# A change to a kernel

A Trainium2 kernel in raw Bass. Each change is traced through the code before it is run; then its result is given, and at the end why.

## The inputs

From the reference program:

~~~python
D_MODEL = 1024
BATCH = 1
SEQ = 256
DEPTH = 1
GRID_W = 64
CTX_LEN = 256
HEAD_DIM = 64
N_Q_HEADS = 8
N_KV_HEADS = 2
Q_PER_KV = N_Q_HEADS // N_KV_HEADS
ATTN_WIDTH = N_Q_HEADS * HEAD_DIM
KV_WIDTH = N_KV_HEADS * HEAD_DIM
WINDOW = 128
BLOCK = 128
ROPE_BASE = 10000.0
ROPE_PAIRS = HEAD_DIM // 4
CONV_WIDTH = D_MODEL // 2
CONV_K = 3
PEER_HEADS = 8
PEER_KEY_DIM = 256
PEER_N_KEYS = 128
PEER_N_EXPERTS = PEER_N_KEYS * PEER_N_KEYS
PEER_TOPK = 16
PEER_CHUNK = 128
N_MOD = 6
EPS = 1e-6
NEG_INF = -1e30
PROJ_SIZES = (ATTN_WIDTH, KV_WIDTH, KV_WIDTH, CONV_WIDTH, CONV_WIDTH, CONV_WIDTH, D_MODEL, D_MODEL)
PROJ_WIDTH = sum(PROJ_SIZES)
PROJ_SPLITS = tuple(int(s) for s in np.cumsum(PROJ_SIZES)[:-1])
KV_START = ATTN_WIDTH
KV_END = ATTN_WIDTH + 2 * KV_WIDTH
DEPTH_2 = 2
N_HEADS = 16
N_KV_HEADS_2 = 4
ROT_DIM = HEAD_DIM // 4
ROPE_THETA = 500000.0
MOBA_BLOCK = 256
MOBA_TOPK = 3
MOBA_QCHUNK = 32
D_FF = 2816
CONV_W = 3
N_A = DEPTH_2 // 2
N_B = DEPTH_2 - N_A
def setup_inputs(seed=0):
    out = dict(first_inputs(seed))
    for name, value in second_inputs(seed + 1).items():
        if name != "x":
            out[name + "_2"] = value
    return out
def setup_inputs(seed=0):
    import zlib
    import numpy as np
    out = dict(_drawn_inputs(seed))
    spreads = {}
    factors = {'attn_sink': 8.0,
     'attn_norm_2': 8.0,
     'kv_norm_2': 8.0,
     'sinks_b_2': 61.225,
     'ffn_norm_2': 4.712,
     'conv_b_2': 8.0,
     'final_norm_2': 8.316}
    for name, (base, spread) in spreads.items():
        noise = np.random.default_rng([zlib.crc32(name.encode()), seed]).standard_normal(out[name].shape)
        drawn = base * np.exp(spread * noise) if base else spread * noise
        out[name] = jnp.asarray(drawn.astype(out[name].dtype))
    for name, factor in factors.items():
        out[name] = (out[name] * factor).astype(out[name].dtype)
    return out
~~~

## The kernel

This version passes the check below. Parts that the changes do not touch are left out, as marked.

~~~python
from contextlib import ExitStack
import numpy as np
import concourse.bass as bass
from concourse import mybir
F32 = mybir.dt.float32
F32R = mybir.dt.float32r
U32 = mybir.dt.uint32
I32 = mybir.dt.int32
ALU = mybir.AluOpType
ACT = mybir.ActivationFunctionType
AX = mybir.AxisListType
P = 128
T = 256
TB = T // P
D = 1024
KT = D // P
# ... lines 17 to 42 left out
SLOTS = 3
CHUNK = 2048
WIDE = 256
# ... lines 46 to 84 left out
def shape_constants():
    c = np.zeros((P, C_END), np.float32)
    c[:, C_IDENT:C_IDENT + P] = np.eye(P)
    for m in range(P):
        d, base = m % HD, m - m % HD
        quarter, half = HD // 4, HD // 2
        first = (d % half) < quarter
# ... lines 92 to 118 left out
        self.eng, self.sem, self.n = eng, sem, 0
        self.before = 0
# ... lines 121 to 134 left out
def build(nc, a, out):
    ctx = ExitStack()
    with ctx:
        def sb(name, shape, dt=F32):
            return ctx.enter_context(nc.sbuf_tensor(name, shape, dt))
        def sem(name):
            return ctx.enter_context(nc.semaphore(name))
# ... lines 142 to 159 left out
        (wlow,) = over(("wlow", [P, SLOTS, CHUNK], F32R))
        wring = sb("wring", [P, SLOTS, CHUNK])
        head_sc, hits = over(("head_sc", [P, TB, PEER_HEADS, 2 * N_KEYS], F32), ("hits", [P, 2, TOPK, TOPK], F32))
        whigh = sb("whigh", [P, SLOTS, CHUNK], F32R)
        g_high, g_low = over(("g_high", [P, FF_TILES, T], F32R), ("g_low", [P, FF_TILES, T], F32R))
        _, c_high, c_low = over(("before_c", [P, 40 * T], F32), ("c_high", [P, KT, T], F32R),
                                ("c_low", [P, KT, T], F32R))
        _, f_high, f_low = over(("before_f", [P, 44 * T], F32), ("f_high", [P, KT, T], F32R),
# ... lines 168 to 172 left out
        a_high, a_low = over(("a_high", [P, KT, T], F32R), ("a_low", [P, KT, T], F32R))
# ... lines 174 to 205 left out
        banks = ctx.enter_context(nc.psum_tensor("banks", [P, 8, 512], F32))
# ... lines 207 to 218 left out
        v2 = arena[:, 2 * KT * T:3 * KT * T].rearrange("p (b n) -> p b n", b=TB)
# ... lines 220 to 228 left out
        mod_sum = spare[:, 0:len(MODS_DVE) * 2 * WIDE].rearrange("p (n s w) -> p n s w", n=len(MODS_DVE), s=2)
# ... lines 230 to 238 left out
        peer_acc = hT[:, :, :].rearrange("p (b k) t -> p b (k t)", b=TB)
# ... lines 240 to 264 left out
        w_rounded, w_split = sem("w_rounded"), sem("w_split")
# ... lines 266 to 286 left out
        dot_ready, gelu_ready, share_ready = sem("dot_ready"), sem("gelu_ready"), sem("share_ready")
        coef_ready, diag_ready = sem("coef_ready"), sem("diag_ready")
        acc_ready, acc_turned, acc_read = sem("acc_ready"), sem("acc_turned"), sem("acc_read")
# ... lines 290 to 296 stand in the diff
        silu_ready, ff_ready = sem("silu_ready"), sem("ff_ready")
        down_made, fall_made = sem("down_made"), sem("fall_made")
        final_rows_in, x_rows_made = sem("final_rows_in"), sem("x_rows_made")
# ... lines 300 to 304 left out
        def mask(first, blocks):
            return const[:, C_MASK + first * P:C_MASK + (first + blocks) * P]
# ... lines 307 to 310 left out
        FIRST_SLOT = 10
        def attention_plan(which):
            heads, each = ((HEADS_1, 2), (HEADS_2, 4), (HEADS_2, 4))[which]
# ... lines 314 to 322 stand in the diff
                                 half=half, last=first + each == 8 * half + 8)
                        group_count[0] += 1
                        g["mask"] = (mask(4 * qb, 4), mask(1 - qb, 1 + qb), mask(9 - qb, 1 + qb))[which]
                        g["bank"] = 6 + qb
                        g["sink0"] = (8 * half, None, 8 + 8 * half)[which]
                        plan["groups"].append(g)
            if which == 0:
                plan.update(q=q1, k=lambda h: kdup1[:, h // 4, :], v=v1, vcol=lambda h: (h // 4) * HD, o=o1)
            elif which == 1:
# ... lines 332 to 334 left out
            groups = plan["groups"]
            def number_quads(g):
                g["quads"] = []
                for _ in range(len(g["heads"]) * g["blocks"] // 4):
                    g["quads"].append((quad_count[0], quad_count[1]))
                    quad_count[0] += 1
                    quad_count[1] += 1
            def number_finish(g):
# ... lines 343 to 349 stand in the diff
                if slot - BACK in plan["at"] and plan["at"][slot - BACK]["last"]:
                    number_finish(plan["at"][slot - BACK])
                if slot - TURN in plan["at"]:
                    number_quads(plan["at"][slot - TURN])
            return plan
        plans = [attention_plan(n) for n in range(3)]
        every_group = [g for plan in plans for g in plan["groups"]]
# ... lines 357 to 360 left out
        def sinks_before(g):
            return sum(f["last"] and f["sink0"] is not None for f in every_group[:g["n"]])
        def exps_before(g):
            return sum(len(f["heads"]) for f in every_group[:g["n"]])
        def norm_bank(norm):
            return banks[:, (4, 5, 4, 6, 7, 6, 6, 6)[norm], 0:T]
        def normed(norm, tiles=KT):
            return norm * KT // 2 + (tiles + 1) // 2
# ... lines 369 to 375 stand in the diff
        fills = [0] * SLOTS
        splits = 0
        def add(src, used, kts=KT, split=True):
            nonlocal splits
            slot = len_of_ring[0] % SLOTS
            len_of_ring[0] += 1
            c = dict(src=src, used=used, slot=slot, kts=kts, landed=16 * (fills[slot] + 1))
            fills[slot] += 1
            if split:
                c["split"] = splits
                splits += 1
            chunks.append(c)
            return c
# ... lines 389 to 391 left out
        for i in in_order:
            in_chunks.append(add(chunk_of(a["w_in"], W_IN_CHUNKS[i]), (proj_made, i) if i else (kv_made, 2)))
        in_chunks[0:2] = in_chunks[1], in_chunks[0]
        out_chunks = [add(chunk_of(w, i), (mix_made, 4 * b + 2 * i + 2), kts=4)
                      for b, w in enumerate((a["w_attn_out"], a["w_conv_out"])) for i in range(2)]
        mix_chunks = [add(chunk_of(a["w_mix_out"], i), (mix_made, 9 + i)) for i in range(4)]
        pq_chunks = [add(chunk_of(a["peer_w_q"], i), (pq_made, i + 1), split=False) for i in range(8)]
        proj2_chunks, wo_chunks, ffn_plan = [], [], []
        for l in range(LAYERS):
            if l == 0:
                srcs = [chunk_of(a["w_qkv_a_2"], i) for i in range(12)]
            else:
                srcs = ([chunk_of(a["w_kv_b_2"], 0)] + [chunk_of(a["w_q_b_2"], i) for i in range(3)] +
# ... lines 405 to 412 stand in the diff
            value = add(chunk_of(a["w_up_2"], up0 + FF_STEPS), (value_made, l * FF_STEPS + 1))
            slots = [gate["slot"], value["slot"], len_of_ring[0] % SLOTS]
            ffn_plan.append(dict(slots=slots, fills=[fills[slots[0]] - 1, fills[slots[1]] - 1, fills[slots[2]]],
                                 split=first))
# ... lines 417 to 421 left out
        to_split = [c for c in chunks if "split" in c]
        def half_views(slot, kts, tensor):
            v = tensor[:, slot, :].rearrange("p (k n) -> p k n", k=kts)
            if kts == 2:
                return [v[:, j, :] for j in range(2)]
            n = CHUNK // kts // 2
            return [v[:, :, j * n:(j + 1) * n] for j in range(2)]
        def ffn_split(l, kind, i, last=False):
            base = 2 * ffn_plan[l]["split"]
# ... lines 431 to 435 left out
        def _(sp):
            held = [None] * SLOTS
            def load(slot, src, used):
                if held[slot] is not None:
# ... lines 440 to 442 left out
            def load_mod(i):
                sp.dma_start(mod_early[i].rearrange("p k n -> p (k n)"), chunk_of(a["w_mod"], i)).then_inc(mod_in[i], 16)
# ... lines 445 to 457 left out
            for l in range(LAYERS + 1):
                while at < len(chunks):
                    c = chunks[at]
                    if c is in_chunks[5]:
                        sp.wait_ge(h_ready, normed(1))
                        sp.dma_start(cT[:, :, :].rearrange("p k t -> p (k t)"), a["peer_sub_keys"]).then_inc(keys_in, 16)
                    if c is proj2_chunks[0][0]:
# ... lines 465 to 467 left out
                    if l < LAYERS and c["used"][0] is value_made:
# ... lines 469 to 472 left out
                def ffn_up(i):
                    for s, made in ((0, gate_made), (1, value_made)):
                        cols = a["w_up_2"][bass.ds(i * P + (2 * l + s) * FF_STEPS * P, P), :]
                        load(slots[s], cols, (made, i + (f0 + 1)))
                def ffn_down(i, slot=slots[2]):
                    rows = a["w_down_2"][bass.ds(i * P + l * FF_STEPS * P, P), :]
# ... lines 479 to 489 left out
            for b in range(TB):
                sp.wait_ge(out_half, 2 * (b + 1))
                sp.dma_start(out[0, b * P:(b + 1) * P, :], tok_a[:, b, :]).then_inc(out_stored, 16)
            sp.wait_ge(out_stored, 16 * TB)
        @block.tensor
        def _(pe):
            high_low = ((a_high, a_low), (c_high, c_low), (f_high, f_low))
            def passes(dst, w, x, k, first, last, w_moves=False):
                (wh, wl), (xh, xl) = w, x
                for n, (l, r) in enumerate(((wh, xh), (wh, xl), (wl, xh))):
# ... lines 500 to 503 left out
            def tile_pair(bank, c, operand, coming=None, only=(0, 1), columns=0):
                for j in only:
                    if columns % 2 == 0:
                        half = j if c["kts"] == KT else columns // 2
                        if j == 0 or c["kts"] == KT:
                            pe.wait_ge(w_split, 2 * c["split"] + half + 1)
# ... lines 510 to 529 left out
            def token_major(dst, c, operand, tb, lo, width):
                for k in range(KT):
                    mm = passes(dst, tuple((lambda k, t=t: t[:, c["slot"], :].rearrange("p (k n) -> p k n", k=KT)
                                            [:, k, lo:lo + width]) for t in (whigh, wlow)),
# ... lines 534 to 547 left out
            def scale_columns(which):
                pe.wait_ge(scale_ready, which + 1)
                for b in range(TB):
# ... lines 551 to 560 left out
            def mod_chunk(p):
                pe.wait_ge(mod_in[MODS_PE[p]], 16)
                for k in range(KT):
                    mm = nc.tensor.matmul(banks[0:2, p % 2, WIDE:2 * WIDE], csil[:, k, :], mod_early[MODS_PE[p]][:, k, :],
# ... lines 565 to 570 left out
            def mod_columns(n):
                pe.wait_ge(mod_added, n + 1)
                for j in range(2):
                    t = 2 * MODS_DVE[n] + j
                    for which in range(2):
                        mm = nc.tensor.matmul(banks[:, 7, 2 * t + which:2 * t + which + 1],
                                              mod_sum[:, n, which, j * P:(j + 1) * P], ones[:, 0:1], start=True,
# ... lines 578 to 589 left out
            def key_value(j, half):
                c = in_chunks[0]
                wh, wl = (t[:, c["slot"], :].rearrange("p (k n) -> p k n", k=KT)[:, :, half * P:(half + 1) * P]
                          for t in (whigh, wlow))
                pe.wait_ge(w_split, 2 * c["split"] + half + 1)
# ... lines 595 to 602 left out
            def score(plan, g):
# ... lines 604 to 606 left out
                if plan["which"] > 0:
                    pe.wait_ge(roped2, (None, 5, 10)[plan["which"]] + g["first"] // 4)
                width = g["blocks"] * P
                each = len(g["heads"]) // 2
                for j, h in enumerate(g["heads"]):
                    base = (h % 2) * HD
                    at = (j % each) * width
                    mm = nc.tensor.matmul(banks[:, 2 + j // each, at:at + width],
                                          plan["q"][base:base + HD, h // 2, g["qb"] * P:(g["qb"] + 1) * P],
                                          plan["k"](h)[base:base + HD, 0:width], start=True, stop=True)
                mm.then_inc(score_made, 1)
            def bank_of(quad):
                if quad >= 2:
# ... lines 620 to 625 stand in the diff
                        at = 4 * n + b
                        if at % g["blocks"] == 0:
                            pe.wait_ge(exp_ready, exps_before(g) + at // g["blocks"] + 1)
# ... lines 629 to 631 left out
            def weigh(plan, g):
                blocks = g["blocks"]
                if g["first"] % 8 == 0 and g["finish_before"] is not None:
# ... lines 635 to 640 stand in the diff
                        at = 4 * n + b
                        h = g["heads"][at // blocks]
                        kb = at % blocks
# ... lines 644 to 648 left out
            def turn_heads(g):
                pe.wait_ge(o_scaled, g["finish"] + 1)
                bank = bank_of(g["finish_quad"])
                for t in range(4):
                    mm = nc.tensor.transpose(banks[:, bank, t * P:(t + 1) * P], tmp[:, g["qb"], t * P:(t + 1) * P],
                                             ident)
                mm.then_inc(quad_turned, 1)
            def attention_slot(plan, slot):
# ... lines 657 to 659 left out
                if slot - WEIGH in at:
                    weigh(plan, at[slot - WEIGH])
                if slot - TURN in at:
# ... lines 663 to 680 stand in the diff
                if slot == 2:
                    for which in range(2):
                        key_value(which, 0)
                        key_value(which, 1)
                if i < 16:
                    if j == 0 and i >= 2:
                        pe.wait_ge(proj_read, i - 1)
                    mm = tile_pair(i % 2, in_chunks[i + 1], high_low[0], (h_ready, 0) if slot == 0 else None, only=(j,))
# ... lines 689 to 708 left out
                if slot == FIRST_SLOT:
# ... lines 710 to 715 left out
            for n, c in enumerate(out_chunks):
# ... lines 717 to 727 left out
            for i, c in enumerate(mix_chunks):
# ... lines 729 to 733 left out
            def key_scores(h):
# ... lines 735 to 737 left out
                for b in range(TB):
# ... lines 739 to 766 left out
            def turn_back(b):
# ... lines 768 to 770 left out
                for g in range(2):
                    for j in range(4):
# ... lines 773 to 775 left out
                        else:
                            nc.tensor.matmul(banks[:, g, j * P:(j + 1) * P], part, ident, start=(j == 0), stop=False,
                                             skip_group_check=True)
                    if b == 0:
                        mm.then_inc(acc_turned, 1)
            def row_by_features(n):
                for g in range(2):
                    for j in range(4):
                        at = D + (4 * g + j) * P
                        mm = nc.tensor.matmul(banks[:, g, j * P:(j + 1) * P], ring[n % RING][:, at:at + P],
                                              diag[:, n % DIAGS, :], start=False, stop=(n == ROWS - 1),
                                              skip_group_check=True)
# ... lines 788 to 815 left out
            for l in range(LAYERS):
                pending = []
                def rotate():
# ... lines 819 to 823 left out
                    if r >= 2:
                        pe.wait_ge(roped2, r - 1)
# ... lines 826 to 830 left out
                def project(n, j):
# ... lines 832 to 836 left out
                    if l == 1:
                        norm = {("k", 0): 4, ("q", 0): 5}.get((kind, c))
# ... lines 839 to 841 left out
                    if kind == "v":
                        if j == 0:
                            pe.wait_ge(w_split, 2 * chunk["split"] + 2)
                            if c == 0:
                                scale_columns(l)
                        mm = token_major(banks[:, m % 2, j * WIDE:(j + 1) * WIDE], chunk, operand, j, 0, WIDE)
                    else:
                        mm = tile_pair(m % 2, chunk, operand,
                                       (h_ready, normed(norm, 0)) if norm and j == 0 else None, only=(j,))
# ... lines 851 to 853 left out
                    if norm is not None and norm != 5:
# ... lines 855 to 858 left out
                    if kind != "v":
                        pending.append(m)
                    m += 1
                plan, chunks2 = plans[1 + l], len(proj2[l])
                for slot in range(plan["slots"]):
                    n, j = divmod(slot, 2)
                    if n < chunks2:
# ... lines 866 to 877 stand in the diff
                    if 0 <= early < 3:
                        pe.wait_ge(o_ready, 4 + 4 * l)
# ... lines 880 to 891 stand in the diff
                        if not (first and l == 0):
                            pe.wait_ge(taken, i + f0)
                        for j in range(2):
                            pe.wait_ge(w_split, ffn_split(l, ("gate", "value")[s], i) + (j + 1))
                            wh, wl = (t[:, slots[s], :].rearrange("p (k n) -> p k n", k=KT)[:, :, j * P:(j + 1) * P]
                                      for t in (whigh, wlow))
                            for k in range(KT):
                                if first and s == 0 and j == 0 and k % 2 == 0:
# ... lines 900 to 905 left out
                        if first and s == 0:
                            norm_sum()
                def down_pair(i, kk, last):
                    pe.wait_ge(w_split, ffn_split(l, "down", i, last) + (kk + 1))
                    weights = (t[:, slots[0 if last else 2], :].rearrange("p (k n) -> p k n", k=2)[:, kk, :]
                               for t in (whigh, wlow))
                    return tuple(weights), tuple(t[:, bass.ds(i * 2 + kk, 1), :].rearrange("p a t -> p (a t)")
                                                 for t in (g_high, g_low))
                def ffn_down(i, first=False, last=False):
                    pe.wait_ge(ff_ready, i + (f0 + 1))
                    for kk in range(2):
                        (wh, wl), (gh, gl) = down_pair(i, kk, last)
                        for t in range(KT):
                            for n, (w, g) in enumerate(((wh, gh), (wh, gl), (wl, gh))):
                                mm = nc.tensor.matmul(banks[:, t // 2, (t % 2) * T:(t % 2 + 1) * T],
                                                      w[:, t * P:(t + 1) * P], g,
                                                      start=(first and t % 2 == 0 and kk == 0 and n == 0),
                                                      stop=(last and kk == 1 and n == 2), skip_group_check=True)
                    mm.then_inc(down_made, 1)
                def ffn_down_banks(i):
                    pe.wait_ge(ff_ready, i + (f0 + 1))
                    halves = [down_pair(i, kk, True) for kk in range(2)]
                    for t in range(KT):
                        for kk, ((wh, wl), (gh, gl)) in enumerate(halves):
                            for n, (w, g) in enumerate(((wh, gh), (wh, gl), (wl, gh))):
                                mm = nc.tensor.matmul(banks[:, t // 2, (t % 2) * T:(t % 2 + 1) * T],
                                                      w[:, t * P:(t + 1) * P], g, start=False,
                                                      stop=(kk == 1 and n == 2), skip_group_check=True)
                        if t % 2:
                            mm.then_inc(fall_made if t < KT - 1 else down_made, 1)
                def x_by_rows():
                    for b in range(TB):
                        for k in range(KT):
                            nc.tensor.matmul(banks[:, 2 * b + k // 4, (k % 4) * P:(k % 4 + 1) * P],
                                             xT[:, k, b * P:(b + 1) * P], ident, start=(k % 4 == 0), stop=False,
                                             skip_group_check=True)
                def down_rows(i, b, kk, last):
                    (wh, wl), (gh, gl) = down_pair(i, kk, last)
                    for g, w in ((gh, wh), (gh, wl), (gl, wh)):
                        for half in range(2):
                            mm = nc.tensor.matmul(banks[:, 2 * b + half, :], g[:, b * P:(b + 1) * P],
                                                  w[:, half * 512:(half + 1) * 512], start=False,
                                                  stop=(last and kk == 1), skip_group_check=True)
                    return mm
                def ffn_down_rows(i, last=False):
                    pe.wait_ge(ff_ready, i + (f0 + 1))
                    if last:
                        for b in range(TB):
                            for kk in range(2):
                                mm = down_rows(i, b, kk, last)
                            mm.then_inc(x_rows_made, 1)
                        return
                    for kk in range(2):
                        for b in range(TB):
                            mm = down_rows(i, b, kk, last)
# ... lines 961 to 977 left out
        def _(act):
# ... lines 979 to 987 left out
            def round_weights(slot, kts, landed_value, only=(0, 1)):
# ... lines 989 to 991 left out
                for j in only:
                    copy(half_views(slot, kts, whigh)[j], half_views(slot, kts, wring)[j]).then_inc(w_rounded, 1)
# ... lines 994 to 1021 left out
            def columns_out(which):
                act.wait_ge(rcol_made, which + 1)
                copy(rcol, banks[:, 7, 0:TB]).then_inc(rcol_read, 1)
            def rows_out(i):
# ... lines 1026 to 1028 left out
                copy(mod_row[:, i % 2, :], banks[0:2, i % 2, WIDE:2 * WIDE]).then_inc(mod_row_read, 1)
# ... lines 1030 to 1045 left out
            def shift(dst, count, group, which, high=None):
                for k in range(KT):
# ... lines 1048 to 1050 left out
                    ins.then_inc(shifted_x if high is not None else shifted, 1)
# ... lines 1052 to 1142 left out
            for g in range(4):
                if g < 2:
                    round_next()
                if g >= 2:
                    for j in (2 * g - 4, 2 * g - 3):
                        act.wait_ge(merge_made, j + 1)
                        pair = slice(2 * j, 2 * j + 2)
                        copy(a_high[:, pair, :], merged[:, pair, :]).then_inc(merge_rounded, 1)
# ... lines 1151 to 1154 left out
            def scores_out(h):
                act.wait_ge(ps_made, h + 1)
                copy(head_sc[:, :, h, :], banks[:, 4 + h % 2, :].rearrange("p (b n) -> p b n", b=TB)).then_inc(ps_read, 1)
# ... lines 1158 to 1212 left out
            for l in range(LAYERS):
                if l == 0:
                    act.wait_ge(gain_ready, 1)
                    round_gained(4, gain2, a_high)
# ... lines 1217 to 1229 left out
                else:
                    query = next(split_next)
                    round_gained(12, vcol[:, V_KVN:V_KVN + KT], f_high, range(3))
                    round_weights(query["slot"], KT, query["landed"], only=(0,))
                    round_gained(12, vcol[:, V_KVN:V_KVN + KT], f_high, (3,))
                    round_weights(query["slot"], KT, query["landed"], only=(1,))
                    square(xT, x_part, 12)
                    round_gained(12, vcol[:, V_ATTN + KT:V_ATTN + 2 * KT], a_high)
                    sqrt(6)
                    round_next()
                def projected(n):
# ... lines 1241 to 1246 left out
                    if kind == "v":
                        for b in range(TB):
                            ins = nc.scalar.activation(v2[:, b, c * WIDE:(c + 1) * WIDE],
                                                       banks[:, m % 2, b * WIDE:(b + 1) * WIDE], ACT.Copy,
                                                       scale=rcol[:, b:b + 1])
                        ins.then_inc(proj2_read, 1)
                    else:
                        if r >= 2:
                            act.wait_ge(roped2, r - 1)
# ... lines 1256 to 1258 left out
                plan, chunks2 = plans[1 + l], len(proj2[l])
                for slot in range(plan["slots"]):
# ... lines 1261 to 1267 stand in the diff
                    if j == 1 and n < chunks2:
                        round_next()
                for _ in range(2):
# ... lines 1271 to 1274 left out
                round_weights(value["slot"], KT, value["landed"], only=(0,))
                round_gained(*to_ffn, (3,))
                round_weights(value["slot"], KT, value["landed"], only=(1,))
# ... lines 1278 to 1282 left out
                def begin(i, s, first):
                    taken, begun = ((gate_taken, gate_begun), (value_taken, value_begun))[s]
                    if not first:
# ... lines 1286 to 1294 left out
                def ffn(i, first=False, last=False):
                    begin(i, 0, first)
# ... lines 1297 to 1300 left out
                    begin(i, 1, first)
# ... lines 1302 to 1310 left out
                ffn(0, first=(l == 0))
# ... lines 1312 to 1316 left out
            for b in range(TB):
# ... lines 1318 to 1334 left out
        def _(pool):
            for n, tile in enumerate(DOT_TILES):
# ... lines 1337 to 1354 left out
            pool.wait_ge(wo_made, 4 * LAYERS)
            pool.dma_start(final_rows, a["final_rows"]).then_inc(final_rows_in, 16)
        @block.vector
        def _(dve):
# ... lines 1359 to 1362 left out
            def angles():
# ... lines 1364 to 1377 left out
                V.tensor_scalar(tmp[:, 0, T:2 * T], turns, -1.0, float(np.pi / 2), ALU.mult, ALU.add).then_inc(angles_ready, 1)
            split_next = iter(to_split)
            def low_weights(slot, kts, count, only=(0, 1)):
                for j, (w, high, low) in enumerate(zip(*(half_views(slot, kts, t) for t in (wring, whigh, wlow)))):
# ... lines 1382 to 1384 left out
                    V.tensor_tensor(low, w, high.bitcast(F32), ALU.subtract).then_inc(w_split, 1)
            def low_next():
                c = next(split_next, None)
                if c is not None:
                    low_weights(c["slot"], c["kts"], 2 * c["split"])
# ... lines 1390 to 1472 left out
            def rope_key():
# ... lines 1474 to 1477 left out
                V.tensor_tensor(kraw[:, 0:T], kraw[:, 0:T], tmp[:, 0, 0:T], ALU.add).then_inc(roped, 1)
            def rope_query(g):
# ... lines 1480 to 1486 left out
                V.tensor_tensor(pair, pair, t, ALU.add).then_inc(roped, 1)
# ... lines 1488 to 1508 left out
            def maxima(g):
                n, heads, width = g["n"], len(g["heads"]), g["blocks"] * P
                lo, each = g["first"] % 8, len(g["heads"]) // 2
# ... lines 1512 to 1534 left out
                    V.tensor_tensor(sinkexp[:, g["half"], g["qb"], :], lowered[:, g["half"], g["qb"], :],
                                    sinks[:, g["sink0"]:g["sink0"] + 8], ALU.subtract).then_inc(sink_shifted, 1)
            def normalise(g):
                half, qb = g["half"], g["qb"]
                dve.wait_ge(exp_ready, exps_before(g) + len(g["heads"]))
# ... lines 1540 to 1547 left out
                V.tensor_tensor(tmp[:, qb, :].rearrange("p (h d) -> p h d", h=8),
                                banks[:, g["bank"], :].rearrange("p (h d) -> p h d", h=8),
                                inverse[:, qb, :].unsqueeze(2).to_broadcast([P, 8, HD]), ALU.mult).then_inc(o_scaled, 1)
# ... lines 1551 to 1602 left out
            for g in range(8):
# ... lines 1604 to 1611 left out
                else:
# ... lines 1613 to 1615 left out
                    V.tensor_tensor(flat(merged[:, sl, :]), flat(merged[:, sl, :]), tmp[:, g % 2, :],
                                    ALU.add).then_inc(merge_made, 1)
                    if g > 4:
                        for j in (g - 5, g - 4)[:1 + (g == 7)]:
                            pair = slice(2 * j, 2 * j + 2)
                            dve.wait_ge(merge_rounded, j + 1)
                            low_pair(flat(a_low[:, pair, :]), flat(merged[:, pair, :]),
                                     flat(a_high[:, pair, :])).then_inc(merge_ready, 1)
# ... lines 1624 to 1745 left out
            def turned_in(b):
# ... lines 1747 to 1756 left out
                if b < TB - 1:
# ... lines 1758 to 1780 left out
            low_next()
            turned_in(1)
            dve.wait_ge(gain_ready, 1)
            low_gained(2, gain2, a_high, a_low)
            low_next()
            def table_scale(which):
                step.mark(V.tensor_tensor(turn[:, 0, :], cos2[:, :], rstd[:, which, :], ALU.mult))
                step.link(V.tensor_tensor(turn[:, 1, :], sin2[:, :], rstd[:, which, :], ALU.mult))
            def both_norms():
# ... lines 1790 to 1793 left out
                low_next()
# ... lines 1795 to 1807 left out
            for l in range(LAYERS):
# ... lines 1809 to 1811 left out
                else:
                    low_gained(5, vcol[:, V_ATTN + KT:V_ATTN + 2 * KT], a_high, a_low)
                    low_next()
# ... lines 1815 to 1817 left out
                def rope_chunk(n):
# ... lines 1819 to 1830 left out
                    V.tensor_tensor(dst, dst, t, ALU.add).then_inc(roped2, 1)
                    r += 1
                plan, chunks2 = plans[1 + l], len(proj2[l])
                for slot in range(plan["slots"]):
# ... lines 1835 to 1839 left out
                    attention_slot(plan, slot)
                    if j == 1 and n < chunks2:
                        low_next()
                    if l == 0 and slot == 7:
                        x_out()
                m += chunks2
                dve.wait_ge(x_scaled, 1)
                to_ffn = (3, 6)[l], vcol[:, V_FFN + l * KT:V_FFN + (l + 1) * KT], f_high, f_low
                for g in range(4):
                    dve.wait_ge(wo_made, 4 * l + g + 1)
                    ins = V.tensor_tensor(flat(xT[:, 2 * g:2 * g + 2, :]), banks[:, g, :],
                                          flat(xT[:, 2 * g:2 * g + 2, :]), ALU.add)
                    ins.then_inc(x_part, 1)
                    if g == 0:
                        low_next()
                    else:
                        dve.wait_ge(x_part, 8 + 8 * l + g)
                        low_group(*to_ffn, g - 1)
                    if g == 1:
                        low_next()
                dve.wait_ge(x_part, 12 + 8 * l)
                low_group(*to_ffn, 3)
                low_next()
                norm_inverse(5 + 2 * l)
                over_tiles = rstd[:, 1, :].unsqueeze(1).to_broadcast([P, 2, T])
                f0, slots = l * FF_STEPS, ffn_plan[l]["slots"]
# ... lines 1866 to 1871 left out
                def taps(i, s, count):
                    begun, done = ((gate_begun, gate_done), (value_begun, value_done))[s]
                    dve.wait_ge(begun, i + (f0 + 1))
                    for back in (1, 2):
                        tap0 = V_CONVW + (l * CONV_W + 2 - back) * 2 * FF_TILES + s * FF_TILES
                        for j in range(2):
                            ins = V.scalar_tensor_tensor(
                                out=cbuf[:, s, j, back:T], in0=ubuf[:, s, j, 0:T - back],
                                scalar=vcol[:, bass.ds(i * 2 + (tap0 + j), 1)], in1=cbuf[:, s, j, back:T],
                                op0=ALU.mult, op1=ALU.add)
# ... lines 1882 to 1886 left out
                def ffn(i, last=False):
# ... lines 1888 to 1902 left out
                    if last:
                        low_weights(slots[0], 2, ffn_split(l, "down", i, last), only=(0,))
# ... lines 1905 to 1907 left out
                    low_weights(slots[0 if last else 2], 2, ffn_split(l, "down", i, last), only=(1,) if last else (0, 1))
# ... lines 1909 to 1913 left out
                low_next()
                if l == LAYERS - 1:
                    break
                for g in range(4):
                    dve.wait_ge(*((fall_made, g + 1) if g < 3 else (down_made, FF_STEPS)))
                    ins = V.tensor_tensor(flat(xT[:, 2 * g:2 * g + 2, :]), banks[:, g, :],
                                          flat(xT[:, 2 * g:2 * g + 2, :]), ALU.add)
# ... lines 1921 to 1926 left out
                low_next()
            dve.wait_ge(final_rows_in, 16)
            for b in range(TB):
                dve.wait_ge(x_rows_made, b + 1)
                for half in (1, 0):
                    if half == 0:
                        dve.wait_ge(rows_squared, 2 * b + 1)
                    cols = slice(half * 512, (half + 1) * 512)
# ... lines 1935 to 1942 left out
def vectors(v):
    order = [v["c"][0], v["c_ctx"], v["b_mod"][0], v["norm1_g"][0], v["norm2_g"][0], v["final_g"], v["conv_w"][0],
             v["kv_norm_2"], v["final_norm_2"], None, v["attn_norm_2"], v["ffn_norm_2"], v["conv_b_2"], None,
             v["conv_w_2"]]
    rows, at = [], 0
    for part, end in zip(order, [8, V_BMOD, V_N1, V_N2, V_FINAL1, V_CONV1, V_KVN, V_FINAL2, V_FINAL2 + KT, V_ATTN, V_FFN,
                                 V_CONVB, V_CONVB + LAYERS * 2 * FF_TILES, V_CONVW, V_END]):
        rows.append(np.zeros((end - at, P), np.float32) if part is None else part.reshape(end - at, P))
        at = end
    sinks = np.concatenate([v["attn_sink"][0], v["sinks_b_2"][0]])
    return np.ascontiguousarray(np.concatenate([np.concatenate(rows).T, np.tile(sinks, (P, 1))], axis=1))
def feature_major(x):
    return np.ascontiguousarray(x.reshape(T, KT, P).transpose(2, 1, 0)).reshape(P, KT * T)
# ... lines 1956 to 1962 stand in the diff
def row_chunks(w):
    w = w.reshape(-1, 2, P, D)
    return np.ascontiguousarray(w.transpose(0, 2, 1, 3)).reshape(-1, CHUNK)
def kernel(**inputs):
# ... lines 1967 to 1969 left out
    arrays = {name: np.ascontiguousarray(inputs[name]) for name in NAMES}
    arrays["w_mod_t"] = np.ascontiguousarray(inputs["w_mod"][0][:, 2 * D:].T)
    arrays["c_rows"] = np.ascontiguousarray(np.tile(inputs["c"], (P, 1)))
    arrays["final_rows"] = np.ascontiguousarray(np.tile(inputs["final_norm_2"].reshape(1, D), (P, 1)))
    arrays["const"] = shape_constants()
    arrays["vectors"] = vectors(inputs)
    arrays["x"], arrays["ctx"] = feature_major(inputs["x"][0]), feature_major(inputs["ctx"][0])
    arrays["peer_sub_keys"] = np.ascontiguousarray(
        inputs["peer_sub_keys"][0].reshape(2 * PEER_HEADS, N_KEYS, P).transpose(2, 0, 1)).reshape(P, 2 * PEER_HEADS * N_KEYS)
# ... lines 1979 to 1985 stand in the diff
        feed[f"in_{name}"] = v
        aps[name] = nc.dram_tensor(f"in_{name}", v.shape, mybir.dt.from_np(v.dtype), kind="ExternalInput").ap()
# ... lines 1988 to 1991 left out
~~~

## The check

Each version is built for the chip and then run in the instruction-level simulator with its race detector on. The run must end, and the outputs must be finite and agree with the reference within bounds. A version can fail by a data race, a semaphore race, a deadlock, NaN or inf, wrong values, a read of memory that it has not written, or a refusal by the build. The simulator fills memory that was never written with NaN and refuses most reads of bytes that still belong to an earlier tile.

## Change 1, to the kernel above

~~~diff
--- before.py
+++ after.py
@@ -290,7 +290,7 @@
         proj2_made, proj2_read = sem("proj2_made"), sem("proj2_read")
         rot2_made, roped2 = sem("rot2_made"), sem("roped2")
         dup2_made, dup2_read = sem("dup2_made"), sem("dup2_read")
-        wo_made, wo_read = sem("wo_made"), sem("wo_read")
+        wo_made, wo_used = sem("wo_made"), sem("wo_used")
         gate_made, value_made = sem("gate_made"), sem("value_made")
         gate_begun, value_begun = sem("gate_begun"), sem("value_begun")
         gate_done, value_done = sem("gate_done"), sem("value_done")
@@ -314,9 +314,13 @@
             plan = dict(groups=[], which=which, high=a_high, low=a_low)
             if which == 0:
                 plan.update(high=o_high, low=o_low)
-            for half in range(heads // 8):
-                for qb in range(TB):
-                    for first in range(8 * half, 8 * half + 8, each):
+            order = [(half, qb, first) for half in range(heads // 8) for qb in range(TB)
+                     for first in range(8 * half, 8 * half + 8, each)]
+            if which > 0:
+                order = [(first // 8, qb, first) for first in range(0, heads, each) for qb in range(TB)]
+            for half, qb, first in order:
+                if True:
+                    if True:
                         blocks = 4 if which == 0 else qb + 1
                         heads_in = list(range(first, first + each, 2)) + list(range(first + 1, first + each, 2))
                         g = dict(n=group_count[0], first=first, heads=heads_in, qb=qb, blocks=blocks,
@@ -343,7 +347,7 @@
                 g["finish"], g["finish_quad"] = finish_count[0], quad_count[0]
                 finish_count[0] += 1
                 quad_count[0] += 1
-            plan["first"], apart = ((FIRST_SLOT, 2), (16, 1), (9, 1))[which]
+            plan["first"], apart = ((FIRST_SLOT, 2), (14, 1), (7, 1))[which]
             plan["at"] = {plan["first"] + apart * n: g for n, g in enumerate(groups)}
             plan["slots"] = max(plan["at"]) + BACK + 2
             for slot in range(plan["slots"]):
@@ -369,7 +373,7 @@
         proj2 = [[("q", n) for n in range(4)] + [("k", n) for n in range(4)] + [("v", n) for n in range(4)],
                  [("k", 0)] + [("q", n) for n in range(3)] + [("v", 0), ("q", 3)]]
         def rot_bank(r):
-            return 0 if r == 12 else 4 + r % 2
+            return {7: 6, 11: 6, 12: 0}.get(r, 4 + r % 2)
         def chunk_of(w, n):
             return w[n * P:(n + 1) * P, :]
         chunks = []
@@ -405,8 +409,8 @@
                         [chunk_of(a["w_kv_b_2"], 1), chunk_of(a["w_q_b_2"], 3)])
             done = sum(len(c) for c in proj2_chunks)
             proj2_chunks.append([add(src, (proj2_made, done + i + 1)) for i, src in enumerate(srcs)])
-            wo_chunks.append([add(chunk_of((a["w_o_a_2"], a["w_o_b_2"])[l], i), (wo_made, 4 * l + i + 1))
-                              for i in range(4)])
+            wo_chunks.append([add(chunk_of((a["w_o_a_2"], a["w_o_b_2"])[l], i),
+                                  (wo_used, 3 * l + i + 1) if i < 3 else (wo_made, 4 * l + 4), kts=2) for i in range(4)])
             first = splits
             up0 = l * 2 * FF_STEPS
             gate = add(chunk_of(a["w_up_2"], up0), (gate_made, l * FF_STEPS + 1))
@@ -620,6 +624,8 @@
                     pe.wait_ge(quad_copied, quad - 1)
                 return 4 + quad % 2
             def turn_probs(g):
+                if g is plans[1]["groups"][0] or g is plans[2]["groups"][0]:
+                    pe.wait_ge(roped2, 7 if g is plans[1]["groups"][0] else 11)
                 for n, (quad, _e) in enumerate(g["quads"]):
                     bank = bank_of(quad)
                     for b in range(4):
@@ -635,6 +641,7 @@
                     pe.wait_ge(o_scaled, g["finish_before"] + 1)
                 if plan["which"] > 0:
                     pe.wait_ge(proj2_read, (None, 9 + g["first"] // 4, 17)[plan["which"]])
+                    pe.wait_ge(roped2, (None, 8, 12)[plan["which"]])
                 for n, (quad, e) in enumerate(g["quads"]):
                     pe.wait_ge(quad_copied, quad + 1)
                     for b in range(4):
@@ -663,18 +670,32 @@
                     turn_probs(at[slot - TURN])
                 if slot in at:
                     score(plan, at[slot])
-            def wo_part(l, g, half):
-                c = wo_chunks[l][g]
-                for j in range(2):
-                    pe.wait_ge(w_split, 2 * c["split"] + j + 1)
-                    for k in range(4 * half, 4 * half + 4):
-                        for n, (w, x) in enumerate(((whigh, a_high), (whigh, a_low), (wlow, a_high))):
-                            mm = nc.tensor.matmul(
-                                banks[:, g, j * T:(j + 1) * T],
-                                w[:, c["slot"], :].rearrange("p (k n) -> p k n", k=KT)[:, k, j * P:(j + 1) * P],
-                                x[:, k, :], start=(half == 0 and j == 0 and k == 0 and n == 0),
-                                stop=(k == KT - 1 and n == 2), skip_group_check=True)
-                return mm
+            def wo_rows(l, i, only=(0, 1)):
+                c = wo_chunks[l][i]
+                halves = []
+                for kk in only:
+                    pe.wait_ge(w_split, 2 * c["split"] + kk + 1)
+                    halves.append([t[:, c["slot"], :].rearrange("p (k n) -> p k n", k=2)[:, kk, :]
+                                   for t in (whigh, wlow)])
+                def product(t, kk, w):
+                    at, k = slice(t * P, (t + 1) * P), 2 * i + kk
+                    for n, (w, x) in enumerate(((w[0], a_high), (w[0], a_low), (w[1], a_high))):
+                        mm = nc.tensor.matmul(banks[:, t // 2, (t % 2) * T:(t % 2 + 1) * T], w[:, at], x[:, k, :],
+                                              start=(k == 0 and t % 2 == 0 and n == 0), stop=(k == KT - 1 and n == 2),
+                                              skip_group_check=True)
+                    return mm
+                if i == 3:
+                    for t in range(KT):
+                        for kk, w in zip(only, halves):
+                            mm = product(t, kk, w)
+                        if t % 2:
+                            mm.then_inc(wo_made, 1)
+                    return
+                for kk, w in zip(only, halves):
+                    for t in range(KT):
+                        mm = product(t, kk, w)
+                if only[-1] == 1:
+                    mm.then_inc(wo_used, 1)
             plan = plans[0]
             for slot in range(plan["slots"]):
                 i, j = divmod(slot, 2)
@@ -866,12 +887,13 @@
                         project(n, j)
                     if slot == 2 * chunks2:
                         rotate()
-                    if l == 1 and slot == 7:
+                    if l == 1 and slot == 5:
                         pe.wait_ge(roped2, 9)
                         for kv in range(KV_HEADS_2):
                             nc.tensor.matmul(banks[:, 6 + kv // 2, (kv % 2) * T:(kv % 2 + 1) * T],
                                              const[:, C_DUP + (kv % 2) * P:C_DUP + (kv % 2 + 1) * P], k2[:, kv // 2, :],
                                              start=True, stop=True).then_inc(dup2_made, 1)
+                    if l == 1 and slot == plan["first"]:
                         pe.wait_ge(dup2_read, 1)
                     attention_slot(plan, slot)
                     early = slot - (plan["first"] + 11)
@@ -880,12 +902,10 @@
                         pe.wait_ge(roped2, r)
                         pe.wait_ge(proj2_read, m)
                         pe.wait_ge(score_read, plan["groups"][-1]["n"] + 1)
-                        wo_part(l, early, 0)
+                        wo_rows(l, min(early, 1), ((0, 1), (0,), (1,))[early])
                 pe.wait_ge(o_ready, 6 + 4 * l)
-                for g in range(4):
-                    if g == 3:
-                        wo_part(l, 3, 0)
-                    wo_part(l, g, 1).then_inc(wo_made, 1)
+                wo_rows(l, 2)
+                wo_rows(l, 3)
                 slots, f0 = ffn_plan[l]["slots"], l * FF_STEPS
                 def ffn_up(i, first=False):
                     for s, made, taken in ((0, gate_made, gate_taken), (1, value_made, value_taken)):
@@ -1261,7 +1281,7 @@
                     n, j = divmod(slot, 2)
                     if j == 1 and n < chunks2:
                         projected(n)
-                    if l == 1 and slot == 7:
+                    if l == 1 and slot == 5:
                         act.wait_ge(dup2_made, 4)
                         copy(flat(kdup2[:, :, :]), banks[:, 6:8, :].rearrange("p b n -> p (b n)")).then_inc(dup2_read, 1)
                     attention_slot(plan, slot)
@@ -1956,7 +1976,7 @@
 NAMES = ["w_mod", "w_in", "w_attn_out", "w_conv_out", "w_mix_out", "peer_w_q", "w_qkv_a_2", "w_o_a_2", "w_kv_b_2",
          "w_q_b_2", "w_o_b_2", "w_up_2", "w_down_2"]
 COLUMN_CHUNKS = {"w_mod": WIDE, "w_in": WIDE, "w_attn_out": 512, "w_conv_out": 512, "w_mix_out": WIDE, "peer_w_q": WIDE,
-                 "w_qkv_a_2": WIDE, "w_kv_b_2": WIDE, "w_q_b_2": WIDE, "w_o_a_2": WIDE, "w_o_b_2": WIDE, "w_up_2": WIDE}
+                 "w_qkv_a_2": WIDE, "w_kv_b_2": WIDE, "w_q_b_2": WIDE, "w_up_2": WIDE}
 def column_chunks(w, width):
     w = w.reshape(-1, w.shape[-2] // P, P, w.shape[-1] // width, width)
     return np.ascontiguousarray(w.transpose(0, 3, 2, 1, 4)).reshape(-1, CHUNK)
@@ -1979,7 +1999,8 @@
     arrays["positions_2"] = np.ascontiguousarray(np.tile(inputs["positions_2"], (P, 1)))
     for name, width in COLUMN_CHUNKS.items():
         arrays[name] = column_chunks(arrays[name], width)
-    arrays["w_down_2"] = row_chunks(arrays["w_down_2"])
+    for name in ("w_down_2", "w_o_a_2", "w_o_b_2"):
+        arrays[name] = row_chunks(arrays[name])
     arrays["peer_uv"] = np.concatenate([inputs["peer_u"][0], inputs["peer_v"][0]], axis=1)
     aps, feed = {}, {}
     for name, v in arrays.items():
~~~

### Trace

1. The hunks, in order.
 - `wo_read` becomes the semaphore `wo_used`.
 - Groups of plans 1 and 2 now run as (first, qb) pairs; banks 6 and 7 alternate.
 - The first slots of plans 1 and 2 move from 16 and 9 to 14 and 7.
 - `rot_bank` sends rotations 7 and 11 to bank 6.
 - The output-projection chunks get `kts=2`; chunks 0 to 2 are released by `wo_used`, chunk 3 by `wo_made` at `4 * l + 4`.
 - `turn_probs` and `weigh` gain waits on `roped2`.
 - `wo_part` becomes `wo_rows`, on banks 0 to 3.
 - PE and ACT do the dup2 step at slot 5; the PE wait on `dup2_read` moves to `plan["first"]`.
 - The early steps issue row chunks 0 and 1; the tail issues 2 and 3.
 - `w_o_a_2` and `w_o_b_2` go through `row_chunks`.

2. Group order. For 16 heads and `each` 4 the list is (0,0,0), (0,1,0), (0,0,4), (0,1,4), (1,0,8), (1,1,8), (1,0,12), (1,1,12). Finishes fall on indices 2, 3, 6, 7, still half 0 before half 1. So `o_ready` at `4 + 4 * l` still means both query blocks of heads 0 to 7, which are feature tiles 0 to 3. Row chunks 0 and 1 read `x[:, k, :]` with k = 0 to 3, so they may go early.

3. Does the earlier start in layer 0 stall the scores? Group n sits at slot 14 + n and needs `roped2` of 5 + n // 2. Key chunk 3 is projected in slots 14 and 15, and its reader, group 6, comes at slot 20. For the values, chunk 8 is projected in slots 16 and 17, and the first `weigh` is at 14 + WEIGH. The value of WEIGH is left out, so this stays unjudged; no fault is charged to it.

4. Banks for rotations. Layer 0 numbers rotations 0 to 7; layer 1 has k0 = 8, q0 = 9, q1 = 10, q2 = 11, q3 = 12. Rotation 7 in bank 6 is read before `roped2` reaches 8, and `pe.wait_ge(roped2, (None, 8, 12)[plan["which"]])` precedes any weigh into bank 6. Rotations through 6 (layer 0) and through 10 (layer 1) use banks 4 and 5, covered by the waits for 7 and 11 in `turn_probs`. Rotation 12 uses bank 0, covered by `roped2, r` at the early step.

5. Dup2 in layer 1. Slot 5 waits `roped2` 9, which is k0, projected in slots 0 and 1. Its readers start at slot 7, after `pe.wait_ge(dup2_read, 1)`. The q2 projection itself occupies slots 6 and 7, so its rotation into bank 6 comes from later work. The raw-copy wait of `rotate` is left out.

6. The row layout. `reshape(-1, 2, P, D)` and the transpose give four chunks of [128, 2 x 1024]; chunk i, half kk holds input rows of tile 2i + kk, matching `k = 2 * i + kk`. `half_views` with `kts == 2` returns those halves. Output tile t lands in bank t // 2, half t % 2, as the vector side reads `banks[:, g, :]`. The start flag falls on k = 0 and even t. The Trainium skill's PSUM page says such a matmul clears written-bits over the whole bank on the quadrants written, so the odd tile then overwrites and later k accumulate. The values are right.

7. Banks 2 and 3 are now written at early 0. All eight scores are issued by `first` + 7, and the early step is at `first` + 11 behind `score_read` of the last group plus 1. Banks 0 and 1 are behind `proj2_read, m` and `roped2, r`.

8. `wo_used` counts: per layer, chunk 0 gives one, chunk 1 only with `only == (1,)`, chunk 2 one. So 1, 2, 3, then 4, 5, 6, matching `3 * l + i + 1`. `wo_made` still gets four per layer, in bank order, now all inside chunk 3.

9. That last fact changes what the first `wo_made` needs. Before, `wo_part(l, 0, 1).then_inc(wo_made, 1)` needed chunk 0 only. Now the first increment comes inside `if i == 3`, after `pe.wait_ge(w_split, 2 * c["split"] + kk + 1)` for both halves of chunk 3. Who raises `w_split` for chunk 3, and when?

10. `w_split` is raised by the vector engine in `low_weights`, called through `low_next` in `to_split` order. In the slot loop it runs once per projection chunk (`if j == 1 and n < chunks2`): 12 times in layer 0. After the loop come three calls: after `g == 0`, at `g == 1`, and one after the last `low_group`. Layer 0 has 12 projections, 4 output chunks, gate and value: 18 splits. With three already done before the loop, the loop ends at split 15, which is output chunk 2, and the three tail calls make chunk 3, gate and value.

11. Is the lead of three sure, since some calls are left out? The earlier code needed chunk 2 split by `wo_part(l, early, 0)` at early 2, before the final `o_ready`, so the lead is at least three. It cannot be four: chunk 3 shares the ring slot of chunk 0 (`SLOTS = 3`), which the earlier code released at `wo_made` of `4 * l + 1`, after `o_ready` of `6 + 4 * l`. A vector split of chunk 3 inside the loop, at or before slot 23, would have stopped the attention work on which that `o_ready` depends, and the earlier version passes. Layer 1 agrees: 6 loop calls, 12 splits, three in the tail.

12. So the vector queue reads, in program order: `dve.wait_ge(wo_made, 4 * l + g + 1)` with g = 0, l = 0, hence 1; the addition to xT; then `if g == 0: low_next()`, which splits chunk 3. The diff alters no line of this block. The tensor queue reads: `wo_rows(l, 2)`, then `wo_rows(l, 3)`, which waits on the split of chunk 3, then the first `wo_made`.

13. Does another path break the circle? The earlier release of slot 0 by `wo_used` 1 lets the sync engine load chunk 3 sooner, and ACT may round it, but only the vector engine writes the low part and raises `w_split`. The Trainium skill's PSUM page calls the VectorE queue strict FIFO, so the split cannot pass the wait ahead of it. PE's matmuls likewise stay behind their wait. The circle holds: the vector engine waits for `wo_made` 1, PE waits for the split that follows that wait.

14. Remaining places: the `column_chunks` dictionary drops both names before `row_chunks` takes them, so neither is reordered twice. `wo_read` has no printed user left. The nested `if True` lines only keep indentation.

15. Weighing: the layout, banks and counts trace clean, apart from the unseen slot offsets. The circle between `wo_made` and the split of chunk 3 is met in layer 0 on every schedule, before any result is stored. The forecast is that the run stops in a deadlock at the first output projection of the second model.

Verdict before the run: it deadlocks (chance of passing: 4 in 100).

### Result

The version deadlocked.

~~~text
DeadlockException: Deadlock detected!
simulate(): machine quiescent with 19 timeline(s) still parked — deadlock:
  core 0 I-11036: parked on SemWait { wait: SyncWait { sync_type: semaphore, id: 219, ant_name: Some("wo_made"), wait_mode: sem_ge_imm, wait_value: Some(8), wait_reg: None }, receive_overhead_ns: 8 }
  core 0 I-13329: parked on SemWait { wait: SyncWait { sync_type: semaphore, id: 219, ant_name: Some("wo_made"), wait_mode: sem_ge_imm, wait_value: Some(1), wait_reg: None }, receive_overhead_ns: 7 }
  core 0 I-167: parked on SemWait { wait: SyncWait { sync_type: semaphore, id: 221, ant_name: Some("gate_made"), wait_mode: sem_ge_imm, wait_value: Some(1), wait_reg: None }, receive_overhead_ns: 0 }
  core 0 I-4085: parked on SemWait { wait: SyncWait { sync_type: semaphore, id: 155, ant_name: Some("w_split"), wait_mode: sem_ge_imm, wait_value: Some(81), wait_reg: None }, receive_overhead_ns: 12 }
  core 0 I-9383: parked on SemWait { wait: SyncWait { sync_type: semaphore, id: 184, ant_name: Some("x_part"), wait_mode: sem_ge_imm, wait_value: Some(9), wait_reg: None }, receive_overhead_ns: 8 }
[cut]
~~~

## Why change 1 failed

Another version passed the same check. Against the failing version:

~~~diff
--- before.py
+++ after.py
@@ -1863,6 +1863,8 @@
                     if l == 0 and slot == 7:
                         x_out()
                 m += chunks2
+                for _ in range(2):
+                    low_next()
                 dve.wait_ge(x_scaled, 1)
                 to_ffn = (3, 6)[l], vcol[:, V_FFN + l * KT:V_FFN + (l + 1) * KT], f_high, f_low
                 for g in range(4):
@@ -1870,13 +1872,9 @@
                     ins = V.tensor_tensor(flat(xT[:, 2 * g:2 * g + 2, :]), banks[:, g, :],
                                           flat(xT[:, 2 * g:2 * g + 2, :]), ALU.add)
                     ins.then_inc(x_part, 1)
-                    if g == 0:
-                        low_next()
-                    else:
+                    if g > 0:
                         dve.wait_ge(x_part, 8 + 8 * l + g)
                         low_group(*to_ffn, g - 1)
-                    if g == 1:
-                        low_next()
                 dve.wait_ge(x_part, 12 + 8 * l)
                 low_group(*to_ffn, 3)
                 low_next()
~~~

The wait count names the chunk. `PROJ_WIDTH` is 4352, so `w_in` has 17 chunks of 256. With 4 `out_chunks` and 4 `mix_chunks` that makes splits 0 to 24 (`pq_chunks` are unsplit). Layer 0 adds 12 projections, 25 to 36, so its output chunks are 37 to 40. The PE waits for `w_split` 81 = 2 * 40 + 0 + 1: the first half of output chunk 3.

In the failing version all four `wo_made` increments of a layer lie inside `if i == 3`, after that wait. The vector engine, which alone raises `w_split`, is parked on `wo_made` 1 (I-13329) at `dve.wait_ge(wo_made, 4 * l + g + 1)`. The `low_next()` that would split chunk 3 stands behind it, under `if g == 0`. Each waits for the other. ACT (likely `x_part` 9) and Pool (`wo_made` 8) wait downstream.

The old kernel held the same vector lines, protected because `wo_part(l, 0, 1).then_inc(wo_made, 1)` needed no chunk 3.

The repair runs two `low_next()` calls before the first `wo_made` wait and removes those under `g == 0` and `g == 1`, so chunk 3 is split first. That is a cure. The rule comes from the code; a chip would hang too (not run), since the Trainium skill's PSUM page makes the VectorE queue strict FIFO and its hang page lists unsatisfiable waits as a cause.

The trace in hindsight. Steps 9 to 12 decided it, and step 11's lead of three is borne out: the PE got past chunk 2 and stopped at 81, chunk 3's first half. Step 2 rested on the left-out meaning of `o_ready`, step 3 on the left-out WEIGH, and step 5 on the left-out raw-copy wait. The result settles step 3's doubt for layer 0, because the PE reached the last output chunk there; layer 1 was reached only in the passing version. Step 13's remark that ACT may round chunk 3 early is supported by the repair, which changes vector lines alone. No second fault was named.

To carry over. When a change moves a semaphore's first increment behind a later operand, find the engine that prepares that operand, and check that its preparing call does not stand behind its own wait for that increment.
